# A change to a kernel

A Trainium2 kernel in raw Bass. Each change is traced through the code before it is run; then its result is given, and at the end why.

## The inputs

From the reference program:

~~~python
D_MODEL = 1024
BATCH = 1
SEQ = 1024
DEPTH = 2
N_MIXERS = 2
N_RET_LAYERS = (DEPTH + N_MIXERS - 1) // N_MIXERS
N_NA_LAYERS = DEPTH // N_MIXERS
MIX_WIDTH = D_MODEL
MEM_LEN = 256
MEM_HEADS = 4
MEM_WIDTH = D_MODEL // 4
MEM_HEAD_DIM = MEM_WIDTH // MEM_HEADS
TOK_WIDTH = MIX_WIDTH - MEM_WIDTH
RET_HEADS = 6
RET_HEAD_DIM = TOK_WIDTH // RET_HEADS
RET_CHUNK = 128
RET_ROPE_BASE = 10000.0
GN_EPS = 1e-5
NA_HEADS = 12
NA_HEAD_DIM = TOK_WIDTH // NA_HEADS
GRID_W = 64
NA_WIN_R = 8
NA_WIN_C = 16
NA_QB = 16
NA_KB = 32
FFN_HIDDEN = ((8 * D_MODEL + 3 * 256 - 1) // (3 * 256)) * 256
EPS = 1e-6
kernel_name = "hybrid_retention_natten_memory_encoder"
_drawn_inputs = setup_inputs
def setup_inputs(seed: int = 0) -> dict:
    key = jax.random.key(seed)
    ks = jax.random.split(key, 16)
    f32 = jnp.float32
    x = jax.random.normal(ks[0], (BATCH, SEQ, D_MODEL), f32)
    mem = jax.random.normal(ks[1], (BATCH, MEM_LEN, D_MODEL), f32)
    norm_g = 1.0 + 0.02 * jax.random.normal(ks[2], (DEPTH, 4, D_MODEL), f32)
    mem_norm_g = 1.0 + 0.02 * jax.random.normal(ks[3], (D_MODEL,), f32)
    mem_w_kv = jax.random.normal(ks[4], (D_MODEL, 2 * MEM_WIDTH), f32) * D_MODEL ** -0.5
    ret_w_in = jax.random.normal(ks[5], (N_RET_LAYERS, D_MODEL, 4 * TOK_WIDTH + MEM_WIDTH), f32) * D_MODEL ** -0.5
    ret_w_out = jax.random.normal(ks[6], (N_RET_LAYERS, MIX_WIDTH, D_MODEL), f32) * MIX_WIDTH ** -0.5
    ret_gn_g = 1.0 + 0.02 * jax.random.normal(ks[7], (N_RET_LAYERS, TOK_WIDTH), f32)
    ret_gn_b = 0.02 * jax.random.normal(ks[8], (N_RET_LAYERS, TOK_WIDTH), f32)
    base = jnp.log(-jnp.log(1.0 - 2.0 ** (-5.0 - jnp.arange(RET_HEADS, dtype=f32))))
    ret_decay = base[None, None, :] + 0.05 * jax.random.normal(ks[9], (N_RET_LAYERS, 2, RET_HEADS), f32)
    na_w_in = jax.random.normal(ks[10], (N_NA_LAYERS, D_MODEL, 3 * TOK_WIDTH + MEM_WIDTH), f32) * D_MODEL ** -0.5
    na_w_out = jax.random.normal(ks[11], (N_NA_LAYERS, MIX_WIDTH, D_MODEL), f32) * MIX_WIDTH ** -0.5
    na_rpb = 0.1 * jax.random.normal(ks[12], (N_NA_LAYERS, NA_HEADS, 2 * NA_WIN_R - 1, 2 * NA_WIN_C - 1), f32)
    ffn_w_in = jax.random.normal(ks[13], (DEPTH, D_MODEL, 2 * FFN_HIDDEN), f32) * D_MODEL ** -0.5
    ffn_w_out = jax.random.normal(ks[14], (DEPTH, FFN_HIDDEN, D_MODEL), f32) * FFN_HIDDEN ** -0.5
    return {"x": x, "mem": mem, "norm_g": norm_g, "mem_norm_g": mem_norm_g, "mem_w_kv": mem_w_kv,
            "ret_w_in": ret_w_in, "ret_w_out": ret_w_out, "ret_gn_g": ret_gn_g, "ret_gn_b": ret_gn_b,
            "ret_decay": ret_decay, "na_w_in": na_w_in, "na_w_out": na_w_out, "na_rpb": na_rpb,
            "ffn_w_in": ffn_w_in, "ffn_w_out": ffn_w_out}
def setup_inputs(seed=0):
    import zlib
    import numpy as np
    out = dict(_drawn_inputs(seed))
    spreads = {}
    factors = {'mem_norm_g': 8.0, 'ret_gn_g': 12.435, 'ret_gn_b': 26.221, 'na_rpb': 25.409}
    for name, (base, spread) in spreads.items():
        noise = np.random.default_rng([zlib.crc32(name.encode()), seed]).standard_normal(out[name].shape)
        drawn = base * np.exp(spread * noise) if base else spread * noise
        out[name] = __import__('jax').numpy.asarray(drawn.astype(out[name].dtype))
    for name, factor in factors.items():
        out[name] = (out[name] * factor).astype(out[name].dtype)
    return out
~~~

## The kernel

This version passes the check below. Parts that the changes do not touch are left out, as marked.

~~~python
import math
import numpy as np
from contextlib import ExitStack
import concourse.bass as bass
from concourse import mybir
P = 128
D = 1024
KD = D // P
SEQ = 1024
HALF = SEQ // 2
TT = HALF // P
MEM = 256
RH = 6
HP = 6
ROWS, GW = 16, 64
TOK_TILES = 8
WARM = 24
FIRST_LO = 6
WR, WC = 8, 16
HID = 2816
KH = HID // P
RING = 3
UW = 1024
QR, QC = 4, 16
KR = WR + QR - 1
K_ROW, K_ROWS = (0, 0, 4, 8), (WR, KR, KR, WR)
K_COL, K_COLS = (0, 8, 24, 40), (24, 32, 32, 24)
KSUM = sum(K_COLS)
COLS = (0, 3, 1, 2)
BIAS_AT = (0, 24, 48, 80)
MASK_AT = (0, 24, 48, 48)
MASKW = 80
OFFS = 12
BIASW = 40
RPB_PAD = 64
VB = HP * P // 2
U_MEM = 0
U_RET = U_MEM + 4
U_RETH = U_RET + 2
U_OUT0 = U_RETH + 4 * RH
U_NA = U_OUT0 + 2 * KD
U_V = U_NA + 2
V_K = (0, 1, 2, 3, 1, 0)
U_NAH = U_V + 2 * len(V_K)
U_OUT1 = U_NAH + 2 * HP
U_END = U_OUT1 + 2 * KD
# ... lines 47 to 53 stand in the diff
    rows, at = [], 0
    for order in (range(4), range(4 * RH + 2), 2 * list(range(KD)), range(2),
                  V_K + tuple(4 + k for k in V_K), range(2 * HP), 2 * list(range(KD))):
        rows += [at + r for r in order]
        at += max(order) + 1
    return rows
K2 = KH // 2
N_IN_FF = 7 * KH
N_OUT_FF = 7 * K2
SLOTS = 6
OP_SLOT = (1, 4, 2, 5, 0, 3)
PAIR_AT = 2
PAIR_SLOT = ((0, 3), (1, 4), (2, 5))
A_OF = {"1": 0, "2": 1, "7": 2, "3": 3, "6": 4, "5": 5, "4": 6}
FIRST_ORDER, ORDER = "76543", "1627543"
NPRE = 6
BY_TILE = 4
EARLY_IN = ((0, "1"), (1, "1"), (0, "2"), (1, "2"), (2, "1"), (2, "2"), (3, "1"), (4, "1"), (3, "2"), (5, "1"), (4, "2"), (5, "2"))
OUT_ORDER = "1765432"
def products():
    main = [(j, p) for j in range(KH) for p in (FIRST_ORDER if j < NPRE else ORDER)]
    main.remove((0, "3"))
    main.insert(main.index((1, "7")) + 1, (0, "3"))
    return list(EARLY_IN) + main
def trunk_program(nc, wpack, w1, w2, x, mem, x_cols, mem_cols, gains, gain_rows, gn, decay, rpb, ropes, decay_consts, na_masks, ident_c, out):
    F32, F32R, BF16 = mybir.dt.float32, mybir.dt.float32r, mybir.dt.bfloat16
    ACT = mybir.ActivationFunctionType
    ALU = mybir.AluOpType
    AX = mybir.AxisListType
    ROW = unit_rows()
    assert len(ROW) == U_END
    h_dram = nc.dram_tensor("h_scratch", [SEQ, D], F32).ap()
    cat_dram = nc.dram_tensor("cat_scratch", [2, KD, P, SEQ], F32).ap()
    memkv_dram = nc.dram_tensor("memkv_scratch", [P, 1024], F32).ap()
    hs_dram = nc.dram_tensor("hidden_scratch", [7, K2, P, HALF], F32).ap()
    PR = products()
    QI = {jp: q for q, jp in enumerate(PR)}
    rpb_n = 12 * 15 * 31
    vw_dram = nc.dram_tensor("value_scratch", [KSUM * ROWS, HP * P], F32)
    rpb_dram = nc.dram_tensor("rpb_scratch", [RPB_PAD + rpb_n + RPB_PAD], F32)
    KB = 1024
    base = (nc.sbuf_base + 31) // 32 * 32
    def at(name, shape, dt, off):
        return nc.alloc_sbuf_tensor_at(name, shape, dt, offset=base + off)
    stage = at("stage", [P, RING, UW], F32, 0)
    whi = at("whi", [P, RING, UW], F32R, 12 * KB)
    wlo = at("wlo", [P, RING, UW], F32R, 24 * KB)
    SM = 36 * KB
    ident = at("ident", [P, P], F32, SM)
    sumsq = at("sumsq", [P, 72], F32, SM + 512)
    msq = at("msq", [P, 72], F32, SM + 800)
    rstd = at("rstd", [P, 72], F32, SM + 1088)
    gT = at("gT", [P, 5, KD], F32, SM + 1376)
    gnT = at("gnT", [P, 2, RH], F32, SM + 1536)
    lgb = at("lgb", [P, 12], F32, SM + 1600)
    lg = at("lg", [P, 2, RH], F32, SM + 1664)
    kdec = at("kdec", [P, 2, RH], F32, SM + 1728)
    cdec = at("cdec", [P, 2, RH], F32, SM + 1792)
    negmax = at("negmax", [P, 4, 2], F32, SM + 1920)
    rowsum = at("rowsum", [P, 4, 2], F32, SM + 1952)
    rowinv = at("rowinv", [P, 4, 2], F32, SM + 1984)
    stats = at("stats", [P, 8, 6], F32, SM + 2048)
    mv = at("mv", [P, 8, 2], F32, SM + 2240)
    gvar = at("gvar", [P, 8], F32, SM + 2304)
    grstd = at("grstd", [P, 8], F32, SM + 2336)
    minus_half = at("minus_half", [P, 8], F32, SM + 2368)
    maxraw = at("maxraw", [P, 4, 2], F32, SM + 2400)
    colc = at("colc", [P, 8], F32, SM + 2528)
    kprod = at("kprod", [P, 2, RH], F32, SM + 2432)
    halfsq = at("halfsq", [P, 12], F32, SM + 2560)
    Z = SM + 3 * KB
    fac8 = at("fac8", [P, TOK_TILES], F32, SM + 2624)
    Y = at("Y", [P, TT, D], F32, Z)
    vfb = at("vfb", [P, 8, 2, P], F32, Z)
    qfb = at("qfb", [P, 2, SEQ], F32, Z)
    kTn = at("kTn", [P, 2, SEQ], F32, Z)
    OC = at("OC", [P, 2, SEQ], F32, Z + 8 * KB)
    Hb = at("Hb", [P, TT, D], F32, Z + 16 * KB)
    gB = at("gB", [P, D], F32, Z + 32 * KB)
    junk = [at("junk0", [P, D], BF16, Z + 36 * KB), at("junk1", [P, D], BF16, Z + 166 * KB)]
    X = Z + 38 * KB
# ... lines 135 to 147 left out
    u2 = at("u2", [P, HALF], F32, X + 122 * KB)
# ... lines 149 to 204 left out
    with ExitStack() as ctx:
# ... lines 206 to 246 left out
        q_sum, q_hi, q_lo, q_lo_dve, q_used = (sem(n) for n in ("q_sum", "q_hi", "q_lo", "q_lo_dve", "q_used"))
# ... lines 248 to 309 left out
        def stored(c):
            return 16 * len([b for b in range(c % 2, c + 1, 2) if b not in DIRECT])
        def unit_bank(n):
            return 2 * (n % 2)
        def banks(r):
            return 4 + r % 2, 6, 7
        def memory_scores(r):
            return PS[:, 4:6, MEM * (r % 2):MEM * (r % 2) + MEM]
        def window(t):
            rows, cols = t // 4, COLS[t % 4]
            return rows, cols, K_ROWS[rows], K_COLS[cols]
        def bias_rows(table, hp, v, first, n):
            w, at_v = K_COLS[COLS[v]], BIAS_AT[v] * (OFFS if table is TB else KR)
            return table[:, hp % 2, at_v + first * w:at_v + (first + n) * w]
        def chunks(t):
            rows, cols, n, w = window(t)
            return [(4 * cols + K_ROW[rows] // QR + c, w * min(QR, n - QR * c)) for c in range((n + QR - 1) // QR)]
        def value_unit(s, u):
            return U_V + len(V_K) * (s // 2) + (2 * (s % 2) + u)
        def value_done(s, i):
            if s % 2 and i == TT - 1:
                return USED[value_unit(s, TT - 1)]
            return v_mm, TT * s + i + 1 - s // 2
        def last_use(s, u):
            return s % 2 == 1 or u < 2
        FIRST = [(s, u, i) for s in range(4) for u in range(4) for i in range(TT)]
        FIRST += [(U_NAH + p // KD, p % KD) for p in range(2 * KD + 1)]
        def first_at(t, steps):
            cost = [VB + 32 if len(item) == 3 else HALF + 32 for item in FIRST]
            return [item for at, item in enumerate(FIRST) if sum(cost[:at]) * steps // sum(cost) == t]
        SPLIT_AT = (-3, -1, 1, 3, 6, 9, 13, 15)
        LO_AT = (-3, 0, 2, 4, 8, 10, 14, 16)
        def next_unit(T):
            return U_NAH + 2 * (T // ROWS + 1) + (T % ROWS) // KD
        def pieces_at(t, total, steps, early=0):
            left = total - early
            return range(early + left * t // steps, early + left * (t + 1) // steps) if t < steps else range(0)
        def units_done(t, total, steps, early=0):
            return [u for u in range(total // KD) if KD * u + KD - 1 in pieces_at(t, total, steps, early)]
        def steps(run):
            return run[1] + 3
        LAST = ROWS + 4
        def w_slot(n):
            return n % RING
        def w_cols(n):
            return slice(0, 2 * VB if U_V <= n < U_NAH else UW)
        def w_come(n):
            return 16 * (1 + sum(w_slot(m) == w_slot(n) for m in range(n)))
        def split_count(n):
            return n + 1 - (len(RET_BLOCKS) if n >= U_OUT0 else 0)
        def ret_op(q):
            return q // 7, RET_ORDER[q % 7]
        def ret_units(r):
            return U_RETH + 4 + 2 * r, U_RETH + 5 + 2 * r
        def ret_place(q):
            return (wop_a[:, 0, :, :], wop_b[:, 0, :, :], wop_a[:, 1, :, :], wop_b[:, 1, :, :])[q % 4]
        def ret_sum(p):
            return {"5": wsum_a[:, 0, :], "6": wsum_a[:, 1, :], "7": wsum_b[:, 0, :], "4": wsum_b[:, 1, :]}[p]
        def ret_weight(q):
            r, p = ret_op(q)
            if p in "123":
                slot = w_slot(ret_units(r)[1 if p == "3" else 0])
                return stage[:, slot, 0:HALF] if p == "1" else stage[:, slot, HALF:2 * HALF]
            return ret_sum(p)
        def ret_lo_done(q):
            r, i = q // 7, q % 7
            if RET_ORDER[i] == "5":
                return q_lo_dve, r + 1
            return q_lo, 6 * r + len([p for p in RET_ORDER[:i + 1] if p != "5"])
        def ret_tokens(p, i, k):
            if p in "124":
                return aT[:, 1 if p == "4" else 0, i, k if p == "1" else 4 + k, :]
            if i == 0:
                return {"5": aT[:, 1, 0, k, :], "3": aT[:, 1, 1, k, :], "7": sum_hi[:, 0, k, :], "6": sum_hi[:, 1, k, :]}[p]
            return {"6": sum_lo[:, 0, k, :], "3": sum_lo[:, 0, 4 + k, :], "7": sum_lo[:, 1, k, :], "5": sum_lo[:, 1, 4 + k, :]}[p]
        def ret_bank(p):
            return PS[:, 4 + RET_PLACE[p], :]
        def weight_summed(p, r):
            return q_sum, 4 * r + "5674".index(p) + 1
        SUMMED = {}
# ... lines 390 to 396 stand in the diff
            return c_sum, SUMMED[what, n]
        T0, T1 = slice(0, HALF), slice(HALF, SEQ)
        def ret_block(r, which):
            h, first = 1 + r // 2, r % 2 == 0
            if which in ("12", "22"):
                dst = kT if first else OC[:, h % 2, :]
            else:
                dst = qT[:, h % 2, :] if first else vT
            return dst[:, T0 if which[0] == "1" else T1]
        def ret_sum_at(r, which):
            if which in ("u2", "u3"):
                return ret_block(r, "12" if which == "u2" else "22")
            return ret_bank({"22": "6", "21": "4", "12": "3"}[which])
        def bank_out(p, r):
            even = r % 2 == 0
            h = 1 + r // 2
            return summed(*{"1": ("11", r), "6": ("22 out", r), "7": ("query", h) if even else ("value", h),
                            "5": ("key", h) if even else ("gate", h)}[p])
        def head_vT(h):
            return vT_first if h == 1 else vT
        RET_DONE = (q_used, 7 * 2 * (RH - 1))
        USED, count = {}, 0
        for n in range(U_END):
            if n in RET_BLOCKS:
                continue
            for l in range(2):
                at_out = n - U_OUT[l]
                if 0 <= at_out < 2 * KD and (at_out % 4 == 3 or at_out == 14):
                    USED[n] = (y_done, 16 * l + 4 * (at_out // 4) + 4)
            if n not in USED:
                count += 1
                USED[n] = (w_used, count)
        D0 = (0, 4)
        def half_sum(s, th, i):
            return (8 if s % 2 else 4 * th) + i
        def halves(s, th, i):
            return 12 * (s // 2) + half_sum(s, th, i) + 1
        W1_EARLY = [2, 0, 1, 4, 6, 8, 10]
        W1_UNITS = W1_EARLY + list(range(1, 2 * KH))
        W1_COUNT = len(W1_UNITS)
        def w1_place(u, early):
            return W1_EARLY.index(u) if u == 0 or early else len(W1_EARLY) + u - 1
        def w1_slot(m):
            return (m + 1) % RING
        def w1_come(l, m):
            return 16 * ((16, 17, 17)[w1_slot(m)] * l + m // RING + 1)
        def gated(l, j, which):
            if j < NPRE:
                return 66 * l + (QI[j, "12"[which]] + 1 if which < 2 else 2 * NPRE + j + 1)
            return 66 * l + 3 * NPRE + 3 * (j - NPRE) + which + 1
        def op_place(q):
            if q in (2, 3):
                return OPX[:, q - 2, :, :]
            return OPS[:, OP_SLOT[(q if q < 2 else q - 2) % SLOTS], :, :]
        def early_tile(j):
            return gB[:, :] if j == 5 else Hb[:, j - 1, :]
        def s1_of(j):
            return s1[:, :] if j == 0 or j >= NPRE else early_tile(j)[:, 0:HALF]
        def sg0_of(j):
            return sg0[:, :] if j == 0 or j >= NPRE else early_tile(j)[:, HALF:D]
        TW_OF = {"5": 0, "6": 1, "7": 2, "4": 3}
        def w1_of(j, p):
            return w1_place(2 * j + (1 if p == "3" else 0), j < NPRE and p in "12")
        def w1_operand(l, j, p):
            if p in TW_OF:
                return TW[:, TW_OF[p], :]
            slot = w1_slot(w1_of(j, p))
            return stage[:, slot, 0:HALF] if p == "1" else stage[:, slot, HALF:2 * HALF]
        def in_bank(l, j, p):
            here, other = (D0[l], 4 - D0[l]) if j % 2 == 0 else (4 - D0[l], D0[l])
            if j < NPRE and p in "12":
                return (4 - D0[l] + 3, 4 - D0[l] + 2, 4 - D0[l] + 1, D0[l], D0[l] + 1, D0[l] + 2)[j]
            place = {"1": 0, "2": 0, "6": 1, "7": 2, "4": 2, "5": 3, "3": 3}[p]
            return here + ((0, 2, 3, 1)[place] if j % 2 == 0 else place)
        def late_bank(l, k):
            return 4 - D0[l] + (0, 3, 2, 1)[k]
        BW_OF = {"1": 0, "5": 0, "2": 1, "7": 2, "4": 2, "6": 3, "3": 4}
        BLOCK_OF = {"1": 0, "2": 1, "3": 3}
        HT_OF = {"1": 0, "2": 1, "4": 3, "5": 4, "6": 5, "7": 6, "3": 7}
        OUT_SET = (0, 1, 0, 0, 1, 0, 1)
# ... lines 477 to 491 left out
        def _(sp):
            issued = [0]
            def load_units(upto):
                for n in range(issued[0], min(upto, U_END)):
                    if n - RING in RET_BLOCKS:
                        r, second = divmod(n - RING - RET_BLOCKS[0], 2)
                        sp.wait_ge(*ret_lo_done(7 * r + RET_ORDER.index("23"[second])))
# ... lines 499 to 581 left out
            def cat_back(l, th, tiles, free=None):
                cols = slice(HALF * th, HALF * th + HALF)
                sp.wait_ge(*(free or (USED[U_OUT[l] - 1] if l else RET_DONE)))
                for k in tiles:
                    sp.wait_ge(oc_st[k % 2], stored(8 * l + k))
                    sp.dma_start(catf[:, k, cols], cat_dram[l, k, :, cols]).then_inc(cat_ld[th][k], 16)
# ... lines 588 to 613 left out
            def store_hidden(l, j):
                g, pair = KH * l + j, K2 * l + j // 2
                for p in ("17", "24563")[j % 2]:
                    if p in "124":
                        sp.wait_ge(f_h, 2 * g + 2)
                    else:
                        sp.wait_ge(f_s, 4 * pair + 1 + "7563".index(p))
                    sp.dma_start(hs_dram[OUT_ORDER.index(p), j // 2, :, :], HT[:, HT_OF[p], :]).then_inc(f_st, 16)
# ... lines 622 to 642 left out
                    if j == NPRE + 1:
                        sp.wait_ge(f_h, 2 * (KH * l + NPRE))
                        for i in range(TT):
                            load_h(16 * l + 8 + i)
                        load_gain(2 * l + 1)
                for q in range(4):
                    load_s(l, q)
                load_w2(l, 0, 0)
                store_hidden(l, KH - 2)
                load_s(l, 4)
                load_s(l, 5)
                load_w2(l, 0, 1)
                load_s(l, 6)
                load_w2(l, 0, 2)
                load_s(l, 7)
                load_w2(l, 2, 0)
                load_s(l, 8)
                load_w2(l, 3, 0)
                store_hidden(l, KH - 1)
                for q in range(9, N_OUT_FF):
                    load_s(l, q)
                    if q in (10, 12):
                        load_w2(l, 2, q // 2 - 4)
                        load_w2(l, 3, q // 2 - 4)
                    if q in (14, 16, 18):
                        load_w2(l, 1, (q - 14) // 2)
                post(1 + 2 * l, 0)
                if l == 0:
                    load_units(U_NA + 5)
                post(1 + 2 * l, 1)
            sp.dma_start(ident[:, :], ident_c).then_inc(c_ids, 16)
            sp.dma_start(gT[:, :, :], gains).then_inc(c_ids, 16)
            load_units(2)
            for part in range(2):
                load_raw(0, part)
            load_units(3)
            load_raw(1, 0)
            load_raw(1, 1)
            load_units(4)
            load_raw(1, 2)
            load_raw(1, 3)
            load_units(5)
            sp.wait_ge(a_hi, KD)
            load_raw(2, 0)
            load_raw(2, 1)
            load_units(6)
            load_raw(2, 2)
            load_raw(2, 3)
            load_pre(0)
            load_pre(1)
            for xi in range(2, 6):
                load_pre(xi)
            load_units(7)
            for xi in range(6, 10):
                load_pre(xi)
            sp.dma_start(colc[:, :], decay_consts[:, 6 * P:6 * P + 8]).then_inc(c_ld, 16)
            sp.dma_start(lgb[:, :], decay.partition_broadcast(P)).then_inc(c_ld, 16)
            sp.dma_start(gnT[:, :, :], gn).then_inc(c_ld, 16)
            sp.wait_ge(*USED[3])
            sp.dma_start(ropeC[:, :], ropes[0, :, :]).then_inc(c_ld, 16)
            sp.dma_start(ropeS[:, :], ropes[1, :, :]).then_inc(c_ld, 16)
            sp.dma_start(rpb_dram[RPB_PAD:RPB_PAD + rpb_n], rpb).then_inc(rpb_st, 16)
            sp.wait_ge(zer, 3)
            for first in (0, RPB_PAD + rpb_n):
                sp.dma_start(bass.AP(rpb_dram, first, [[8, 8], [1, 8]]),
                             kprod[0:8, :, :].rearrange("p a c -> p (a c)")[:, 0:8]).then_inc(rpb_st, 16)
            load_units(U_RET + 5)
            sp.wait_ge(memv_rdy, 1)
            sp.wait_ge(ev_dve, 2)
            sp.dma_start(memkv_dram[:, 0:512], bdK_ret[:, :, :].rearrange("p a c -> p (a c)")).then_inc(mkv_st, 16)
            sp.dma_start(memkv_dram[:, 512:1024], memV_ret[:, :, :].rearrange("p a c -> p (a c)")).then_inc(mkv_st, 16)
            sp.wait_ge(pre_sq, 8)
            sp.wait_ge(sq_dve, 2)
            sp.dma_start(dconst[:, :, :], decay_consts[:, 0:6 * P].rearrange("p (a c) -> p a c", a=6)).then_inc(c_ids, 16)
            load_units(U_RETH + 6)
            store_cat(0)
            load_units(U_RETH + 7)
            store_cat(1)
            for h in range(1, RH):
                load_units(U_RETH + 4 * h + 6)
# ... lines 723 to 729 stand in the diff
            for th in range(2):
                cat_back(0, th, [KD - 2])
            out_phase(0)
            ffn(0)
            def load_bias(hp):
                if hp:
                    sp.wait_ge(tb_rdy, hp)
                for g in range(2):
                    for p in range(QR):
                        first = RPB_PAD + (2 * hp + g) * 465 + 31 * (QR - 1 - p) - 8
                        src = bass.AP(rpb_dram, first, [[1, QC], [31, OFFS], [1, BIASW]])
                        for half, dst in ((g, TR), (1 - g, TRswap)):
                            at_p = GW * half + QC * p
                            sp.dma_start(dst[at_p:at_p + QC, :, :], src).then_inc(tb_ld, 16)
            sp.wait_ge(g_used, N_OUT_FF)
            sp.wait_ge(t_done, turned(6))
            sp.wait_ge(mkv_st, 32)
            sp.wait_ge(pre_sq, 26)
            sp.dma_start(bdK_na[:, :, :].rearrange("p a c -> p (a c)"), memkv_dram[:, 0:512]).then_inc(mkv_ld, 16)
            sp.dma_start(memV_na[:, :, :].rearrange("p a c -> p (a c)"), memkv_dram[:, 512:1024]).then_inc(mkv_ld, 16)
            sp.dma_start(nmask[:, :], na_masks).then_inc(mkv_ld, 16)
            sp.wait_ge(rpb_st, 48)
            load_bias(0)
            def store_values(s):
                sp.wait_ge(v_ea, 2 * s + 2)
                sp.wait_ge(v_ed, 2 * s + 2)
                for cols in range(4):
                    w = K_COLS[cols]
                    for p in range(2):
                        at_p = GW * p + K_COL[cols]
                        row = ROWS * sum(K_COLS[:cols]) + (8 * (s % 2) + p) * w
                        dst = bass.AP(vw_dram, row * HP * P + VB * (s // 2), [[HP * P, w], [2 * w * HP * P, TT], [1, VB]])
                        sp.dma_start(dst, Vs[at_p:at_p + w, s % 2, :, :]).then_inc(v_st[s % 2], 16)
            def load_values(hp):
                for b in range(2):
                    sp.wait_ge(v_st[b], 128 if hp < HP // 2 else 256)
                if hp >= 2:
                    sp.wait_ge(oc_rdy, 10 + hp - 1)
                for cols in range(4):
                    keys = QR * K_COLS[cols]
                    src = bass.AP(vw_dram, ROWS * sum(K_COLS[:cols]) * HP * P + P * hp,
                                  [[HP * P, keys], [keys * HP * P, 4], [1, P]])
                    sp.dma_start(Vc[0:keys, hp % 2, 4 * cols:4 * cols + 4, :], src).then_inc(vc_ld[hp % 2], 16)
            load_units(U_V + 8)
            store_values(0)
            load_units(U_V + 11)
            store_values(1)
            load_units(U_V + 14)
            store_values(2)
            load_values(0)
            store_cat(8)
            load_bias(1)
            load_units(U_NAH + 5)
            store_values(3)
            load_values(1)
            store_cat(9)
            for hp in range(1, HP):
                if hp == HP - 1:
                    for k in range(3):
                        cat_back(1, 0, [k], (k_last, 2 * k + 2))
                load_units(U_NAH + 2 * hp + 7)
                if hp + 1 < HP:
                    load_bias(hp + 1)
                if hp == HP - 1:
                    cat_back(1, 0, range(3, KD - 2))
                store_cat(9 + hp)
                if hp + 1 < HP:
                    load_values(hp + 1)
            load_units(U_OUT1 + 5)
            cat_back(1, 0, [KD - 2])
            cat_back(1, 1, range(KD - 1))
            load_units(U_OUT1 + 8)
            before_out(1)
            out_phase(1)
            ffn(1)
            for i in range(TT):
                sp.wait_ge(h_st[i], 16 * (N_E // TT + (i == TT - 1)))
        @block.gpsimd
        def _(pool):
            done = [0]
# ... lines 810 to 975 left out
            def weight_sum(r, p):
# ... lines 977 to 979 left out
                if p == "5":
                    pool.wait_ge(w_in[w_slot(first)], w_come(first))
                    pool.wait_ge(w_in[w_slot(second)], w_come(second))
                    pool.wait_ge(*(ret_lo_done(7 * r - 7 + RET_ORDER.index("5")) if r else USED[U_RETH + 3]))
# ... lines 984 to 992 left out
                if r:
                    pool.wait_ge(*ret_lo_done(7 * r - 7 + RET_ORDER.index(p)))
# ... lines 995 to 1093 left out
        def _(act):
# ... lines 1095 to 1100 left out
            def his(upto):
                for n in range(done[0], min(upto, U_END)):
# ... lines 1103 to 1106 left out
                    if n == U_OUT0:
                        act.wait_ge(*ret_lo_done(7 * (2 * RH - 3) + RET_ORDER.index("5")))
                        used = ret_lo_done(7 * (2 * RH - 3) + RET_ORDER.index("4"))
# ... lines 1110 to 1307 left out
            def ffn(l):
# ... lines 1309 to 1317 left out
                for q in range(N_OUT_FF):
# ... lines 1319 to 1331 left out
                    if q in (72, 73, 75, 76) and l == 0:
                        k0 = 2 * (72, 73, 75, 76).index(q)
# ... lines 1334 to 1443 left out
            def block_hi(q):
# ... lines 1445 to 1447 left out
                else:
                    act.wait_ge(q_used, q - 3)
# ... lines 1450 to 1455 left out
            def first_product(r):
                act.wait_ge(q_used, 7 * r + 1)
# ... lines 1458 to 1473 left out
            for h in range(1, RH + 1):
# ... lines 1475 to 1528 left out
                elif h == RH - 1:
                    act.wait_ge(*summed("query", h))
                    act.wait_ge(*summed("key", h))
# ... lines 1532 to 1574 left out
            for T in range(HP * ROWS + 4):
# ... lines 1576 to 1589 left out
                if t in SPLIT_AT:
                    cat_split(1, [SPLIT_AT.index(t)])
                if t in (6, 12, 17):
                    his(U_OUT1 + 4 + (6, 12, 17).index(t))
# ... lines 1594 to 1596 left out
        def _(dve):
# ... lines 1598 to 1724 left out
            def hidden_sum(l, j, p):
                g, base = KH * l + j, N_IN_FF * l
                dst, with_, after = {"6": (u2[:, :], s1_of(j), (f_ea, gated(l, j, 0))),
                                     "7": (up1[:, :], u2[:, :], (f_ed, 5 * g + 1)),
                                     "5": (up1[:, :], up1[:, :], (f_ed, 5 * g + 2)),
                                     "4": (sg1[:, :], u2[:, :], (f_ed, 5 * g + 1)),
                                     "3": (up0[:, :], u2[:, :], (f_ed, 5 * g + 1))}[p]
# ... lines 1732 to 1807 left out
            def ffn(l):
# ... lines 1809 to 1820 left out
                for j in range(1, KH):
                    for p, part in (("6", 0), ("7", 1), ("5", 2), ("4", 3), ("3", 0)):
# ... lines 1823 to 1825 left out
                        if j == KH - 1 and p in "54":
                            out_lo(l, "54".index(p))
                    if j < KH - 1:
                        hidden_part(l, j, 0)
                for q in range(N_OUT_FF):
# ... lines 1831 to 1851 left out
                    if q in (72, 73, 75, 76) and l == 0:
                        k0 = 2 * (72, 73, 75, 76).index(q)
# ... lines 1854 to 2106 left out
            def token_lo_late(k):
                dve.wait_ge(s_hi_late, 5 + k)
                dve.tensor_tensor(sum_lo[:, 0, 4 + k, :], xraw[:, 0, 4 + k, :], aT[:, 1, 1, k, :].bitcast(F32),
                                  ALU.subtract).then_inc(s_lo_four, 1)
            def first_sum_lo():
                for k in range(4):
                    dve.wait_ge(s_hi_late, k + 1)
                    dve.tensor_tensor(sum_lo[:, 1, 4 + k, :], xraw[:, 1, 4 + k, :], aT[:, 1, 0, k, :].bitcast(F32),
                                      ALU.subtract).then_inc(s_lo_one, 1)
            def product_sum(r, what):
                need, with_ = {"u2": ("6", "u2"), "u3": ("7", "u2"), "22": ("5", "u3"), "21": ("4", "u2"), "12": ("3", "u2")}[what]
                if what == "u2":
                    dve.wait_ge(c_one, r + 1)
                else:
                    dve.wait_ge(*summed(with_, r))
                dve.wait_ge(q_used, 7 * r + RET_ORDER.index(need) + 1)
                dve.tensor_tensor(ret_sum_at(r, what), ret_bank(need), ret_sum_at(r, with_), ALU.add).then_inc(c_sum, 1)
            def block_lo(r):
                q = 7 * r + RET_ORDER.index("5")
                place = ret_place(q)
                dve.wait_ge(q_hi, q + 1)
                dve.tensor_tensor(place[:, 1, :], ret_weight(q), place[:, 0, :].bitcast(F32), ALU.subtract).then_inc(q_lo_dve, 1)
            def turn_pairs(dst, bank, cols):
                dve.tensor_tensor(rtmp[0:64, :], bank[64:128, :], ropeS[64:128, cols], ALU.mult)
                link(dve.tensor_tensor(rtmp[64:128, :], bank[0:64, :], ropeS[0:64, cols], ALU.mult))
                link(dve.tensor_tensor(bank, bank, ropeC[:, cols], ALU.mult))
                return dve.tensor_tensor(dst, bank, rtmp[:, :], ALU.add)
            def query_first(r):
                dve.wait_ge(q_used, 7 * r + RET_ORDER.index("2") + 1)
                if r >= 2:
                    dve.wait_ge(qfb_rdy, r // 2)
                    dve.wait_ge(*summed("key", r // 2))
                turn_pairs(ret_block(r, "11"), ret_bank("2"), T0).then_inc(c_sum, 1)
            def key_second(r):
                dve.wait_ge(*summed("11", r))
                turn_pairs(ret_block(r, "22"), ret_sum_at(r, "22"), T1).then_inc(c_sum, 1)
            def query_second(r):
                dve.wait_ge(*summed("21", r))
                turn_pairs(ret_block(r, "21"), ret_sum_at(r, "21"), T1).then_inc(c_sum, 1)
            def key_first(r):
                dve.wait_ge(*summed("12", r))
                turn_pairs(ret_block(r, "12"), ret_sum_at(r, "12"), T0).then_inc(c_sum, 1)
            def value_first(r):
                dve.wait_ge(q_used, 7 * r + RET_ORDER.index("2") + 1)
                dve.tensor_tensor(ret_block(r, "11"), ret_bank("2"), xrow[:, T0], ALU.mult).then_inc(c_sum, 1)
            def scaled_block(r, which):
                dve.wait_ge(*summed(which, r))
                dve.tensor_tensor(ret_block(r, which), ret_sum_at(r, which), xrow[:, T0 if which == "12" else T1],
                                  ALU.mult).then_inc(c_sum, 1)
            for t in range(steps(RUN_A0) + 1):
                mem_step(RUN_A0, t)
                if t == 0:
                    scale_ropes(1)
                decays(t)
                token_sums(t)
                for ago in range(4):
                    for u in units_done(t - ago, 4 * KD, steps(RUN_A0)):
                        if u < 2:
                            rotate(U_RETH + u, (qT[:, 0, :], kT[:, :])[u], (ago,))
                        elif u == 2 and ago < 2:
                            take_scaled(U_RETH + u, vT_first, (ago,))
                        elif ago < 2:
                            take_gate(0, (ago,))
            first_sum_lo()
            for h in range(1, RH + 1):
                values(h)
                if h < RH:
                    r = 2 * h - 2
                    product_sum(r, "u2")
                    block_lo(r)
                    if h == 1:
                        for k in range(2):
                            token_lo_late(k)
                    scan(h, lambda c: product_sum(r, "u3") if c == 3 else None)
                    product_sum(r, "22")
                    query_first(r)
                    key_second(r)
                    product_sum(r, "21")
                    query_second(r)
                    product_sum(r, "12")
# ... lines 2187 to 2195 stand in the diff
                    scaled_block(r + 1, "21")
                    scaled_block(r + 1, "22")
                    product_sum(r + 1, "12")
                    scaled_block(r + 1, "12")
                    if h == RH - 1:
                        cat_split(0, range(2))
                    continue
                cat_split(0, range(2, 4))
                scan(h)
                cat_split(0, range(4, KD - 2))
                group_norm(h)
                cat_split(0, range(KD - 2, KD - 1))
                gated_values(h)
            out_phase(0)
            ffn(0)
            turn(6)
            for i in range(TT):
                dve.wait_ge(h_st[i], 64)
            def take_k(n):
                dve.wait_ge(*USED[n])
                for th in range(2):
                    ins = dve.tensor_copy(kTn[:, ((n - U_NAH) // 2) % 2, HALF * th:HALF * th + HALF],
                                          PS[:, 2 + th, :])
                ins.then_inc(ev_dve, 1)
            def take_values(s, i):
                dve.wait_ge(*value_done(s, i))
                if s >= 2:
                    dve.wait_ge(v_st[s % 2], 128 * (s // 2))
                dve.tensor_copy(Vs[:, s % 2, i, :], PS[:, i, 0:VB]).then_inc(v_ed, 1)
            for t in range(steps(RUN_A1) + 1):
                mem_step(RUN_A1, t)
                for item in first_at(t, steps(RUN_A1)):
                    if len(item) == 3 and item[1] == 3 and item[2] % 2:
                        take_values(item[0], item[2])
                    if item == (U_NAH + 1, KD - 1):
                        take_k(U_NAH + 1)
            for T in range(HP * ROWS + 4):
                q, t = T - 4, T - (HP - 1) * ROWS
                if q >= 0 and q % 4 == 3:
                    if q % ROWS == 3:
                        place[0] = output_place(10 + q // ROWS)
                    dve.wait_ge(pv, R_ROW + q + 1)
                    cols = place[0][:, (q % ROWS - 3) * GW:(q % ROWS + 1) * GW]
                    ins = dve.tensor_copy(
                        cols.rearrange("q (p g c) -> q g p c", p=QR, g=4),
                        PS[:, 7, 0:4 * GW].rearrange("q (g p c) -> q g p c", g=4, p=QR)[:, :, :, ::-1])
                    ins.then_inc(o_ev, 1)
                    if q % ROWS == ROWS - 1:
                        dve.wait_ge(o_ev, o_count(R_ROW + q + 1))
                        dve.engine_nop().then_inc(oc_rdy, 1)
                if T < HP * ROWS:
                    peak(R_ROW + T, T % ROWS, T // ROWS)
                if 0 <= T - 1 < HP * ROWS:
                    normalise(R_ROW + T - 1, False)
                if t < -2 and T % ROWS == ROWS - 2:
                    take_k(next_unit(T))
                if t in LO_AT:
                    cat_split(1, [LO_AT.index(t)])
            out_phase(1)
            ffn(1)
        @block.tensor
        def _(pe):
            def three(dst, stat, mov, start, stop, onto=False):
                pe.matmul(dst, stat[0], mov[0], start=start, stop=False, skip_group_check=onto)
                pe.matmul(dst, stat[0], mov[1], start=False, stop=False, skip_group_check=onto)
                return pe.matmul(dst, stat[1], mov[0], start=False, stop=stop, skip_group_check=onto)
            def wtile(n, k):
                c = slice(k * P, (k + 1) * P)
                return whi[:, w_slot(n), c], wlo[:, w_slot(n), c]
            def turn(t, free, part=range(KD)):
                pe.wait_ge(a_hi, a_before(t))
                pe.wait_ge(a_lo, a_before(t))
                Yt = set_tiles(t)
                pe.wait_ge(xs, tiles_before(t + 1))
                for k in part:
                    for s, v in free(k):
                        pe.wait_ge(s, v)
                    for i in range(TT):
                        ins = pe.transpose(PS[:, turn_bank(t, k), i * P:(i + 1) * P],
                                           Yt[:, i, k * P:(k + 1) * P], ident[:, :])
# ... lines 2276 to 2379 left out
            def in_product(l, q):
# ... lines 2381 to 2403 left out
                if j == 0 and p not in "12":
                    pe.wait_ge(r_lo, 5 * l + 1 + "76543".index(p))
# ... lines 2406 to 2574 left out
            def block_product(q):
# ... lines 2576 to 2579 left out
                if r % 2 == 0 and p in "16":
                    pe.wait_ge(ktok_rdy, 2 * h - 1 + "16".index(p))
                if p == "2":
                    pe.wait_ge(c_one, r + 1)
                elif p == "4":
                    pe.wait_ge(*summed("u3", r))
# ... lines 2586 to 2603 left out
                ins.then_inc(q_used, 1)
            def chunk_scores(h):
# ... lines 2606 to 2609 left out
                else:
                    pe.wait_ge(*summed("key", h - 1))
# ... lines 2612 to 2620 left out
                else:
                    pe.wait_ge(*summed("value", h - 1))
# ... lines 2623 to 2826 left out
~~~

## The check

Each version is built for the chip and then run in the instruction-level simulator with its race detector on. The run must end, and the outputs must be finite and agree with the reference within bounds. A version can fail by a data race, a semaphore race, a deadlock, NaN or inf, wrong values, a read of memory that it has not written, or a refusal by the build. The simulator fills memory that was never written with NaN and refuses most reads of bytes that still belong to an earlier tile. The race detector takes semaphore waits and drains, with what follows from them, as order. Queue order serves between TensorE's matmuls and transposes, except in the row-tile case below; on another engine it does not order a compute instruction's write after an earlier compute instruction's read, whatever the distance. It also counts as data races, when nothing orders them, two engines on one PSUM bank and 32-partition quadrant, reads included; two matmuls from different row tiles of one tiling mode into one bank and quadrant; and two Pool instructions in which different Q7 cores both read or both write the same 16 partitions, the cores being counted from each operand's start partition. A wait on an engine's compute instruction covers its earlier compute instructions. Most reads of SBUF or PSUM bytes last written under another tensor's name are refused, padding included.

## Change 1, to the kernel above

~~~diff
--- before.py
+++ after.py
@@ -47,7 +47,7 @@
 N_T = 34
 N_E = 32
 RET_BLOCKS = range(U_RETH + 4, U_OUT0)
-RET_ORDER = "1627543"
+RET_ORDER = "1672543"
 RET_PLACE = {"1": 0, "2": 0, "6": 1, "7": 2, "4": 2, "5": 3, "3": 3}
 N_RET = 14 * (RH - 1)
 def unit_rows():
@@ -390,7 +390,7 @@
         for h in range(1, RH):
             a, b = 2 * h - 2, 2 * h - 1
             for item in (("u2", a), ("u3", a), ("22", a), ("11", a), ("22 out", a), ("21", a), ("query", h), ("12", a),
-                         ("u2", b), ("11", b), ("key", h), ("u3", b), ("22", b), ("21", b), ("value", h), ("22 out", b),
+                         ("u2", b), ("key", h), ("u3", b), ("11", b), ("22", b), ("21", b), ("value", h), ("22 out", b),
                          ("12", b), ("gate", h)):
                 SUMMED[item] = len(SUMMED) + 1
         def summed(what, n):
@@ -723,7 +723,7 @@
                 if h == RH - 1:
                     load_units(U_OUT0)
                     cat_back(0, 0, range(2), (q_used, 7 * (2 * RH - 3) + 1))
-                    cat_back(0, 0, range(2, KD - 2), (q_used, 7 * (2 * RH - 3) + 3))
+                    cat_back(0, 0, range(2, KD - 2), (q_used, 7 * (2 * RH - 3) + RET_ORDER.index("2") + 1))
                 store_cat(h + 1)
             load_units(U_OUT0 + 5)
             cat_back(0, 1, range(KD - 2))
@@ -2187,9 +2187,9 @@
                     group_norm(h)
                     product_sum(r + 1, "u2")
                     block_lo(r + 1)
-                    value_first(r + 1)
                     key_first(r)
                     product_sum(r + 1, "u3")
+                    value_first(r + 1)
                     product_sum(r + 1, "22")
                     gated_values(h)
                     product_sum(r + 1, "21")
~~~

### Trace

1. The hunks, in order.
- `RET_ORDER` becomes "1672543": product 7 moves to index 2 and product 2 to index 3. It touches `q_used`, `q_hi` and `q_lo` positions, `ret_place` slots, and banks 4 and 6.
- `SUMMED`: for odd blocks, "key" and "u3" are now numbered before "11". It touches `c_sum` targets.
- `cat_back(0, 0, range(2, KD - 2), ...)`: the `q_used` offset becomes index("2") + 1 = 4, was 3.
- DVE: `value_first(r + 1)` moves behind `product_sum(r + 1, "u3")`.

2. Do `c_sum` numbers match DVE order? Even block: u2, u3 (in the scan), 22, `query_first` ("11"), `key_second` ("22 out"), 21, `query_second` ("query"), 12. That is the table's unchanged first part. Odd block after the change: u2, `key_first` ("key"), u3, `value_first` ("11"), 22, 21, `scaled_block` 21 ("value"), 22 ("22 out"), 12, then 12 scaled ("gate"). The table reads the same. For h=1, key is 10, u3 11, "11" 12, 22 13; the last is 18. h=5 starts at 73 and ends at 90. `block_lo` increments `q_lo_dve`, not `c_sum`, so it does not shift the count.

3. Bank 4. `RET_PLACE` puts 1 and 2 there. Product 2 waits `c_one >= r + 1`, after ACT's `first_product`, which waits `q_used >= 7 * r + 1`. Product 7 between them writes bank 6, so a first-matmul clear there leaves bank 4's written bits alone, as the Trainium skill's PSUM page gives the zero region as one bank. `value_first` and `query_first` wait on index("2") + 1, now 7r+4. The next block's product 1 has `bank_out("1")` = "11" as its release, whose number moved with the call.

4. Bank 6. Products 7 and 4 share it. Product 4 at index 5 waits `summed("u3", r)`. Product 7 of an odd block needs the even block's "query" finished; its `bank_out` entry says so, and DVE does it before any odd-block work. An even block needs "value" of the previous block, also earlier on DVE. The PE line using `bank_out`, and the start of block 0, are left out.

5. Can PE and DVE wait on each other? Odd r=1: u2 needs product 6 (`q_used` 9), `key_first` needs the even 12 sum, u3 needs product 7 (`q_used` 10), `value_first` needs product 2 (11), 22 needs product 5 (12). The targets rise in queue order. Under the old DVE order `value_first` would have asked for 11 before u3's 10, legal but slower. Product 5 uses bank 7, released by "key", which stands before u3 and needs no odd product. Product 4 (13) needs u3, already met by product 7. Even r=0: u2 needs 2, u3 3, 22 5, `query_first` 4, `product_sum` 21 6, 12 7. No cycle shows. Last r=9 repeats this with offset 63.

6. SBUF targets. `value_first` writes `vT` T0; u3 writes `OC` T1 and reads the u2 block in `OC` T0. Disjoint, so swapping them changes neither operand. Moving the `vT` write later cannot bring it before an older reader.

7. Weight operands. `ret_place(q)` is q % 4 and `act.wait_ge(q_used, q - 3)` frees that place by number, whatever product sits there. `ret_lo_done` counts non-"5" entries up to an index: for r=0, 7 now gives 3 and 2 gives 4; "5" stays at index 4 and 4 still gives 5. The U_OUT0 waits keep their numbers.

8. Stage ring. A load over the first unit waits `ret_lo_done` of "2", now `q_lo` 6r+4, later than before, and covers product 2's reading. Could Pool's next `weight_sum(r + 1, "5")` precede that lo in its queue? It needs both new units and the second waits for this lo, so such an order would hang. Likewise `weight_sum(r, "7")` must precede the lo part of 7, one place earlier. The Pool calling order is left out, so this remains an unsettled risk.

9. Tokens and `catf`. Product 7 reads `sum_hi[:, 0]` and `sum_lo[:, 1, k]`; product 2 reads `aT[:, 0, i, 4 + k]`. The block-0 readiness waits are left out. The old offset 3 was exactly product 2's completion, and product 1's wait covers the first two tiles; the new 4 is again product 2's, at `q_used` 67. The extra product 7 cannot be blocked by SP: it needs units loaded by `load_units(U_OUT0)` just before. Later products wait through `RET_DONE`, the total 70, unchanged.

10. Weighing. Every printed position-dependent count follows the new order. The riskiest access is product 2's accumulation onto bank 4 after 7; `pe.wait_ge(c_one, r + 1)` closes it against ACT's read. What remains is a possible hang in the unprinted Pool order, or a block-0 wait placed for the old order. No printed line leads there, so the forecast is a pass.

Verdict before the run: it passes the check (chance of passing: 72 in 100).

### Result

The version passed the check. It also gave the right result on a Trainium2 chip.

## Why change 1 passed

A near version failed with a data race:

~~~text
RaceCondition: Single-core race (core 0)
WRITE(catf_85) without proper synchronization with prior op READ(aT_84) which is PE instruction #1687, but this WRITE is only synchronized with PE instructions through #1676. The current op is SDMA packets on HWDGE queue of SP (qSPDynamicHW) engines 0,1,2,3,4,5,6,7,8,9,10,11,12,13,14,15 (#73 on engine 0).
Prior Instruction I-15210 :  PE Matmult out=[dt.float32@PS_set+2048:[[4096, 128], [1, 512]]] in=[dt.float32r@aT_84_set+2048:[[16384, 128], [1, 512]], dt.float32r@wop_a_139_set+1536:[[2048, 128], [1, 128]]] start_tensor_calc=False stop_tensor_calc=False tile_size=(128, 128) tile_position=(0, 0) 
[cut]
~~~

From that version to this one:

~~~diff
--- before.py
+++ after.py
@@ -724,5 +724,5 @@
                     load_units(U_OUT0)
                     cat_back(0, 0, range(2), (q_used, 7 * (2 * RH - 3) + 1))
-                    cat_back(0, 0, range(2, KD - 2), (q_used, 7 * (2 * RH - 3) + 3))
+                    cat_back(0, 0, range(2, KD - 2), (q_used, 7 * (2 * RH - 3) + RET_ORDER.index("2") + 1))
                 store_cat(h + 1)
             load_units(U_OUT0 + 5)
~~~

The easiest place to break is the reload of `catf` while the last retention block still reads `aT`. In block r = 9 the products occupy `q_used` 64 to 70. The old order "1627543" puts product 2 at 66. The new order puts product 7 at 66 and product 2 at 67.

The load of tiles 2 to 5 now waits `7 * (2 * RH - 3) + RET_ORDER.index("2") + 1` = 67. Product 2 has then finished reading `aT[:, 0, i, 4 + k, :]`.

The near version kept `+ 3`, which is 66, so its wait covered the block only through product 7. Its message fits product 2. The output `PS_set+2048` is bank 4, and `aT_84_set+2048` is the slice `4 + k` at k = 0, with i = 0. For q = 66, `ret_place` gives `wop_a[:, 1]`, whose low half starts at 1536. The unordered write is to `catf`, from the SP queue. That the two names share bytes comes from the message, as their allocations are left out. The rule that only waits and drains, with what follows from them, order the load comes from the check.

The other counts move along: `SUMMED` lists key, u3, "11" in the order DVE now runs them, and `value_first` looks up its position through `index("2")`.

The trace in hindsight. Step 9 decided it: the old 3 was product 2's completion and the new 4 is again, 67 in block 9.

Step 9 is false in two places. "needs units loaded by `load_units(U_OUT0)` just before": U_OUT0 is U_RETH + 24, and the preceding `load_units(U_RETH + 4 * h + 6)` at h = 5 already goes to U_RETH + 26, so that call adds nothing. "Later products wait through `RET_DONE`": the later `cat_back` loads wait for 70, not products.

Steps 4, 8 and 9 left the `bank_out` wait, the Pool calling order and the block-0 readiness waits open as unprinted. The pass shows no hang or race there in the simulator, and the separate chip run gave the right result.

To carry over. When a product order changes, recompute every literal completion count that stands for "this product has finished reading", above all a DMA's wait before it overwrites the operand; deriving it from the order table keeps it right.
